# A change to a kernel

A Trainium2 kernel in raw Bass. Each change is traced through the code before it is run; then its result is given, and at the end why.

## The inputs

From the reference program:

~~~python
D_MODEL = 1024
BATCH = 1
SEQ = 512
DEPTH = 1
DEC_BATCH = 1
DEC_SEQ = 64
PAST_LEN = 1024
CHUNK = 64
EPS = 1e-6
WINDOW = 128
A_HEADS = 8
A_KV_HEADS = 2
A_HEAD_DIM = 64
A_GROUP = A_HEADS // A_KV_HEADS
A_WIDTH = A_HEADS * A_HEAD_DIM
A_KV_WIDTH = A_KV_HEADS * A_HEAD_DIM
B_HEADS = 4
B_KEY_DIM = 128
B_VAL_DIM = 128
B_KEY_WIDTH = B_HEADS * B_KEY_DIM
B_WIDTH = B_HEADS * B_VAL_DIM
MIX_WIDTH = A_WIDTH + B_WIDTH
N_IN = A_WIDTH + 2 * A_KV_WIDTH + 2 * B_KEY_WIDTH + 2 * B_WIDTH
N_GROUPS = 4
EXPERTS_PER_GROUP = 4
N_EXPERTS = N_GROUPS * EXPERTS_PER_GROUP
TOP_K = 2
D_EXPERT = 256
kernel_name = "hybrid_swa_sink_hgrn2_hmoe_stream_step"
_drawn_inputs = setup_inputs
def setup_inputs(seed: int = 0) -> dict:
    key = jax.random.key(seed)
    ks = jax.random.split(key, 24)
    f32 = jnp.float32
    w_hist = min(WINDOW, PAST_LEN)
    nrm = lambda k, shape, scale: jax.random.normal(k, shape, f32) * scale
    return {
        "x_prompt": nrm(ks[0], (BATCH, SEQ, D_MODEL), 1.0),
        "x_sample": nrm(ks[1], (DEC_BATCH, DEC_SEQ, D_MODEL), 1.0),
        "cache_k": nrm(ks[2], (DEPTH, DEC_BATCH, w_hist, A_KV_HEADS, A_HEAD_DIM), 1.0),
        "cache_v": nrm(ks[3], (DEPTH, DEC_BATCH, w_hist, A_KV_HEADS, A_HEAD_DIM), 1.0),
        "state_hgrn": nrm(ks[4], (DEPTH, DEC_BATCH, B_HEADS, B_KEY_DIM, B_VAL_DIM), 0.5),
        "norm1_g": 1.0 + nrm(ks[5], (DEPTH, D_MODEL), 0.05),
        "w_in": nrm(ks[6], (DEPTH, D_MODEL, N_IN), D_MODEL ** -0.5),
        "attn_sink": nrm(ks[7], (DEPTH, A_HEADS), 0.5),
        "lower_bounds": nrm(ks[8], (DEPTH + 1, B_KEY_WIDTH), 0.1),
        "hgrn_norm_g": 1.0 + nrm(ks[9], (DEPTH, B_WIDTH), 0.05),
        "w_o": nrm(ks[10], (DEPTH, MIX_WIDTH, D_MODEL), MIX_WIDTH ** -0.5),
        "norm2_g": 1.0 + nrm(ks[11], (DEPTH, D_MODEL), 0.05),
        "w_router_group": nrm(ks[12], (DEPTH, D_MODEL, N_GROUPS), D_MODEL ** -0.5),
        "b_router_group": nrm(ks[13], (DEPTH, N_GROUPS), 0.01),
        "w_router_expert": nrm(ks[14], (DEPTH, N_GROUPS, D_MODEL, EXPERTS_PER_GROUP), D_MODEL ** -0.5),
        "b_router_expert": nrm(ks[15], (DEPTH, N_GROUPS, EXPERTS_PER_GROUP), 0.01),
        "w_gate": nrm(ks[16], (DEPTH, N_EXPERTS, D_MODEL, D_EXPERT), D_MODEL ** -0.5),
        "w_up": nrm(ks[17], (DEPTH, N_EXPERTS, D_MODEL, D_EXPERT), D_MODEL ** -0.5),
        "w_down": nrm(ks[18], (DEPTH, N_EXPERTS, D_EXPERT, D_MODEL), D_EXPERT ** -0.5),
        "final_norm_g": 1.0 + nrm(ks[19], (D_MODEL,), 0.05),
    }
def setup_inputs(seed=0):
    import zlib
    import numpy as np
    out = dict(_drawn_inputs(seed))
    spreads = {}
    factors = {'attn_sink': 5.756, 'b_router_group': 4.888, 'b_router_expert': 8.0}
    for name, (base, spread) in spreads.items():
        noise = np.random.default_rng([zlib.crc32(name.encode()), seed]).standard_normal(out[name].shape)
        drawn = base * np.exp(spread * noise) if base else spread * noise
        out[name] = __import__('jax').numpy.asarray(drawn.astype(out[name].dtype))
    for name, factor in factors.items():
        out[name] = (out[name] * factor).astype(out[name].dtype)
    return out
~~~

## The kernel

This version passes the check below. Parts that the changes do not touch are left out, as marked.

~~~python
from contextlib import ExitStack
import numpy as np
import concourse.bass as bass
from concourse import mybir
ALU = mybir.AluOpType
ACT = mybir.ActivationFunctionType
AX = mybir.AxisListType
F32 = mybir.dt.float32
F32R = mybir.dt.float32r
I32 = mybir.dt.int32
P = 128
D = 1024
KC = D // P
# ... lines 14 to 18 left out
NCHUNK = TOK // CHUNK
# ... lines 20 to 34 left out
AHEAD = UNROLL
# ... lines 36 to 43 left out
EARLY = NCHUNK + 2
# ... lines 45 to 57 left out
def program(nc, io):
    ctx = ExitStack()
    with ctx:
# ... lines 61 to 95 left out
        before = place("before", [P, NT, NE])
# ... lines 97 to 261 left out
            sem(n) for n in ("out_ready", "x2_ready", "ssq2_ready", "rstd2_ready", "h2_ready"))
        h2_stored = sems("h2_stored", NT)
        h2_turned, h2T_act, h2T_dve, logits_ready, logits_taken = (
            sem(n) for n in ("h2_turned", "h2T_act", "h2T_dve", "logits_ready", "logits_taken"))
        route_diff, route_exp, picks_ready, rank_ready, hot_ready, slots_ready = (
            sem(n) for n in ("route_diff", "route_exp", "picks_ready", "rank_ready", "hot_ready", "slots_ready"))
        over_hot_ready, over_slots_ready, over_ready = (
            sem(n) for n in ("over_hot_ready", "over_slots_ready", "over_ready"))
        k_stored, v_stored = sem("k_stored"), sem("v_stored")
        table_ready, steer_ready, xg_clear = sem("table_ready"), sem("steer_ready"), sem("xg_clear")
        expert_in, down_in = sems("expert_in", UNROLL), sems("down_in", UNROLL)
        gathered, stored = sems("gathered", UNROLL), sems("stored", 2)
        col_copied, dma_cleared = sem("col_copied"), sem("dma_cleared")
        x_turned_a, x_turned_b, xT_act, xT_dve, gu_ready, silu_ready, hh_ready = (
            sem(n) for n in ("x_turned_a", "x_turned_b", "xT_act", "xT_dve", "gu_ready", "silu_ready", "hh_ready"))
        hh_turned, hhT_ready, y_ready, y_act, y_dve = (
            sem(n) for n in ("hh_turned", "hhT_ready", "y_ready", "y_act", "y_dve"))
        gu_hi_done, gu_lo_done, gates_ready = sem("gu_hi_done"), sem("gu_lo_done"), sem("gates_ready")
        pair_in = [sems(f"pair_in{i}_", NT) for i in range(2)]
        sum_ready, ssq3_ready, rstd3_ready, final_ready = (
            sem(n) for n in ("sum_ready", "ssq3_ready", "rstd3_ready", "final_ready"))
        out_stored = sem("out_stored")
        groups = []
        for t in range(NT):
            groups.append(("f", t, "act"))
        groups += [("k", 0, "dve"), ("k", 1, "dve")]
        groups += [("v", 0, "act"), ("v", 1, "act")]
        groups += [("q", 2 * m, "dve") for m in range(GROUP)]
        first_filler = len(groups)
        groups += [("q", 2 * m + 1, "dve") for m in range(GROUP)]
        groups += [("i", t, "act") for t in range(NT)]
        groups += [("b", i, "dve") for i in range(2 * BH)]
        groups += [("g", t, "act") for t in (NT - 1, 0, 1, 2, 3)]
        ring_of = {"f": 0, "k": 1, "v": 1, "q": 2, "i": 3, "b": 4, "g": 5}
        emptied = {}
        count = {"act": 0, "dve": 0}
        for n, (_, _, who) in enumerate(groups):
            count[who] += 1
            emptied[n] = (who, count[who])
        last_of = {}
        for n, (kind, _, _) in enumerate(groups):
            last_of[ring_of[kind]] = n
        of_kind = {kind: [n for n, g in enumerate(groups) if g[0] == kind] for kind in ring_of}
        def wait_emptied(eng, kinds):
            for who, s in (("act", proj_act), ("dve", proj_dve)):
                last = [emptied[n][1] for k in kinds for n in of_kind[k] if emptied[n][0] == who]
                if last:
                    eng.wait_ge(s, max(last))
        late_q = of_kind["q"][GROUP:]
        slots = [late_q[0:2], late_q[2:4]] + [[n] for n in of_kind["i"]] + [of_kind["b"][2 * m:2 * m + 2] for m in range(BH)] + \
                [[n] for n in of_kind["g"]]
        assert len(slots) >= NCHUNK + 2
        def w_slot(k):
            return wo_raw if k == len(W_GROUPS) + 1 else ring[:, k % RING, :, :]
        def w_loaded(k):
            return 48 if k >= len(W_GROUPS) else 16
        def w_columns(k):
            return W_GROUPS[k][1] if k < len(W_GROUPS) else 512
        def w_high(k, c):
            if k >= len(W_GROUPS):
                return wo_chunks[(k - len(W_GROUPS)) * KC + c]
            return w_hi[k % RING][:, c, 0:w_columns(k)]
        def w_raw(k, c):
            raw = w_slot(k)[:, c, 0:w_columns(k)]
            if k < len(W_GROUPS) and W_GROUPS[k][0] == Q0:
                return raw.rearrange("p (b m d) -> p m b d", b=KV, m=GROUP)
            return raw
        def w_low(k):
            return w_lo_q if k < len(W_GROUPS) and W_GROUPS[k][0] == Q0 else w_lo[k % RING]
        def w_split(k, v):
            if k < len(W_GROUPS) and W_GROUPS[k][0] == Q0:
                return v.rearrange("p (m b d) -> p m b d", b=KV, m=GROUP)
            return v
        def h_lo(c):
            return (hT_lo_a, hT_lo_b)[c // (KC // 2)][:, c % (KC // 2), :]
        splits = {3: (4, 0, 4), 4: (4, 4, KC), 8: (5, 0, 4), 9: (5, 4, KC),
                  EARLY + 2: (len(W_GROUPS), 0, 3), EARLY + 3: (len(W_GROUPS), 3, 6)}
        halved = [n for n, (kind, t, _) in enumerate(groups) if kind in "fig" and t == NT - 1]
        assert rows_of(NT - 1) == DEC and 2 * DEC == P
        out_half = kf[0:DEC, 0, :]
        def half_home(n):
            return {"f": logf, "i": vf, "g": gg}[groups[n][0]][0:DEC, NT - 1, :]
        def bank(b, n=512):
            return ps[:, b, 0:n]
        def turned_bank(t):
            return 0 if t == NT - 1 else 2
        def rank_cols(t):
            return ps[:, 6, (t - NT + 1) * NE:(t - NT + 2) * NE] if t >= NT - 1 else ps[:, 4, t * NE:(t + 1) * NE]
        def tok(t):
            return slice(t * P, t * P + rows_of(t))
        first = 0
        block = ctx.enter_context(nc.Block())
        @block.sync
        def _(sp):
            def store_out(t):
                sp.wait_ge(final_ready, t + 1)
                dst = io["y_p"][tok(t), :] if t < PROMPT_TILES else io["y_s"]
                sp.dma_start(dst, pair[0:rows_of(t), t, 0:D]).then_inc(out_stored, 16)
            def w_group(k):
                if k < len(W_GROUPS):
                    a, n = W_GROUPS[k]
                    sp.dma_start(w_slot(k)[:, :, 0:n],
                                 io["w_in"][:, a:a + n].rearrange("(c p) n -> p c n", p=P)).then_inc(w_in[k], 16)
                else:
                    cols = slice(512 * (k - len(W_GROUPS)), 512 * (k - len(W_GROUPS)) + 512)
                    att = io["w_o"][0:HEADS * HD, cols].rearrange("(b m d) n -> b d m n", b=KV, m=GROUP)
                    for b in range(KV):
                        sp.dma_start(w_slot(k)[b * HD:(b + 1) * HD, 0:GROUP, :], att[b]).then_inc(w_in[k], 16)
                    sp.dma_start(w_slot(k)[:, GROUP:KC, :],
                                 io["w_o"][HEADS * HD:, cols].rearrange("(h p) n -> p h n", p=P)).then_inc(w_in[k], 16)
            sp.dma_start(g1_rows, io["g1"].rearrange("(c p) -> c p", p=P)).then_inc(gains_in, 16)
            for t in range(NT):
                src = io["x_p"][tok(t), :] if t < PROMPT_TILES else io["x_s"]
                sp.dma_start(x_first[0:rows_of(t), t, :], src).then_inc(x_in[t], 16)
                if t == 0:
                    for part in range(2):
                        rows = slice(part * KC // 2, (part + 1) * KC // 2)
                        sp.dma_start(w_slot(0)[:, rows, :], io["w_in"][:, F0:F0 + BW].rearrange(
                            "(c p) n -> p c n", p=P)[:, rows, :]).then_inc(w_first[part], 16)
                if t == 1:
                    sp.dma_start(lb_t[:, :], io["lower"].rearrange("a k -> (a k)").partition_broadcast(P)).then_inc(
                        lb_in, 16)
            w_group(1)
            for b in range(KV):
                sp.dma_start(sink_bc[b * CHUNK:(b + 1) * CHUNK, :],
                              io["sink"][b * GROUP:(b + 1) * GROUP].partition_broadcast(CHUNK)).then_inc(small_in, 16)
            sp.dma_start(ng_bc[:, :], io["ng"].partition_broadcast(P)).then_inc(small_in, 16)
            sp.dma_start(w_route[:, :, 0:NG], io["w_rg"].rearrange("(c p) g -> p c g", p=P)).then_inc(small_in, 16)
            for g in range(NG):
                sp.dma_start(w_route[:, :, NG + g * EPG:NG + (g + 1) * EPG],
                              io["w_re"][g].rearrange("(c p) e -> p c e", p=P)).then_inc(small_in, 16)
            sp.dma_start(b_route[:, 0:NG], io["b_rg"].partition_broadcast(P)).then_inc(small_in, 16)
            sp.dma_start(b_route[:, NG:NG + NE], io["b_re"].rearrange("g e -> (g e)").partition_broadcast(P)).then_inc(
                small_in, 16)
            sp.dma_start(kout[:, 0, :], io["cache_k"]).then_inc(ck_in, 16)
            sp.dma_start(V[:, 4, :], io["cache_v"]).then_inc(cv_in, 16)
            sp.dma_start(io["k_win_s"][0:CHUNK, :], io["cache_k"][CHUNK:WINDOW, :]).then_inc(out_stored, 16)
            sp.dma_start(io["v_win_s"][0:CHUNK, :], io["cache_v"][CHUNK:WINDOW, :]).then_inc(out_stored, 16)
            for k in range(RING, len(W_GROUPS) + 2):
                sp.wait_ge(proj_ready, last_of[min(k - RING, len(W_GROUPS) - 2)] + 1)
                w_group(k)
                if k == 3:
                    sp.wait_ge(v_ready, NT)
                    sp.dma_start(io["v_win_p"], V[:, PROMPT_TILES - 1, :]).then_inc(v_stored, 16)
                    sp.dma_start(io["v_win_s"][CHUNK:WINDOW, :], V[0:DEC, 5, :]).then_inc(v_stored, 16)
            sp.wait_ge(kout_ready, 1)
            sp.dma_start(io["k_win_p"], kout[:, 0, :]).then_inc(k_stored, 16)
            sp.dma_start(io["k_win_s"][CHUNK:WINDOW, :], kout[0:DEC, 1, :]).then_inc(k_stored, 16)
            sp.dma_start(g2_bc[:, :], io["g2"].partition_broadcast(P)).then_inc(gains_in, 16)
            sp.dma_start(s_sample[:, :].rearrange("k (h v) -> k h v", h=BH),
                         io["state"].rearrange("h k v -> k h v")).then_inc(s_in, 16)
# ... lines 413 to 478 left out
        def _(pool):
# ... lines 480 to 489 left out
            def rstd(which, t, n, scale, waited, signal, src=None, dst=None, rows=P):
                pool.wait_ge(waited, t + 1)
                src = stats[:, which, t:t + 1] if src is None else src
                dst = stats[:, which + 3, t:t + 1] if dst is None else dst
# ... lines 494 to 590 left out
            for s in range(UNROLL):
                following = s + 1 + AHEAD
                if s < UNROLL - 1:
                    pool.wait_ge(x_turned_b, s + 2)
                    gather(following % UNROLL, table_tok[:, following:following + 1])
# ... lines 596 to 628 left out
        def _(act):
# ... lines 630 to 673 left out
                    ins = act.activation(vT[:, t * HALF:(t + 1) * HALF], bank(b, HALF), ACT.Copy)
                elif kind == "i":
                    ins = act.activation(vf[0:rows_of(t), t, :], ps[0:rows_of(t), b, :], ACT.Copy, scale=scale)
                else:
                    ins = act.activation(gg[0:rows_of(t), t, :], ps[0:rows_of(t), b, :], ACT.Silu, scale=scale)
                ins.then_inc(proj_act, 1)
            first_squares(0)
            h_high(0)
            act.wait_ge(dve_consts, 1)
            high(0, 0, 4)
            high(0, 4, KC)
            h_high(1)
            first_squares(1)
            first_squares(2)
            act.wait_ge(lb_diff, 1)
            act.activation(lb_t[:, :], lb_t[:, :], ACT.Exp).then_inc(lb_exp, 1)
            h_high(2)
            for n in range(first_filler):
                if groups[n][2] == "act":
                    empty(n)
                kind, index, _ = groups[n]
                if kind == "f" and index < 2:
                    h_high(3 + index)
                    first_squares(3 + index)
                if (kind, index) == ("f", 2):
                    high(1, 0, KC)
                if kind == "v":
                    high(2, index * KC // 2, (index + 1) * KC // 2)
                if (kind, index) == ("q", 2):
                    act.wait_ge(v_turned, 1)
                    for tile in range(PROMPT_TILES):
                        act.activation(V[:, tile, :], ps[:, 7, tile * P:(tile + 1) * P], ACT.Copy,
                                       scale=stats[:, 3, tile:tile + 1]).then_inc(v_ready, 1)
                    act.activation(V[0:DEC, 5, :], ps[0:DEC, 6, 0:KVW], ACT.Copy,
                                   scale=stats[0:DEC, 3, NT - 1:NT]).then_inc(v_ready, 1)
                if (kind, index) == ("q", 4):
                    high(3, 0, KC)
                if groups[n][0] == "k" and groups[n][1] == 1:
                    for t in range(NT):
                        act.wait_ge(f_ready, t + 1)
                        act.activation(logf[0:rows_of(t), t, :], logf[0:rows_of(t), t, :], ACT.Ln).then_inc(logf_ready, 1)
            def exps(c):
                lo, hi, _, _ = window(c)
                par = c % 2
                act.wait_ge(negm_ready, c + 1)
                act.activation(small[:, 3, par, :], small[:, 2, par, :], ACT.Exp)
                for m in range(GROUP):
                    last = act.activation(s_buf[:, par, m, lo:hi], s_buf[:, par, m, lo:hi], ACT.Exp,
                                          bias=small[:, 1, par, m:m + 1], accum_out=small[:, 4, par, m:m + 1])
                last.then_inc(exp_done, 1)
            def pt_before(c):
                act.wait_ge(p_turned, c + 1)
                act.wait_ge(pv_done, c - 1)
                act.activation(pt[:, c % 2, 0, :], bank(4), ACT.Copy).then_inc(pt_act, 1)
            def cum_exps(t):
                r = rows_of(t)
                qin, kin, qex, _, kdec, _ = hgrn_buffers(t)
                act.wait_ge(cum_ready, t + 1)
                if t:
                    act.wait_ge(rec_sum, t)
                cums = ps[:, 2:4, :].rearrange("p b (h w t) -> p (b h) w t", h=2, w=2)
                act.activation(qin[:, :, 0:r], cums[:, :, 0, 0:r], ACT.Exp).then_inc(cum_exp, 1)
                act.activation(kin[:, :, 0:r], cums[:, :, 0, 0:r], ACT.Exp, scale=-1.0).then_inc(cum_exp, 1)
                act.activation(qex[:, :, 0:r], cums[:, :, 1, 0:r], ACT.Exp).then_inc(cum_exp, 1)
                act.activation(kdec[0:r, :, :], ps[0:r, 5, :].rearrange("p (h k) -> p h k", h=BH),
                               ACT.Exp).then_inc(cum_exp, 1)
            def rec_squares(t):
                r = rows_of(t)
                act.wait_ge(rec_sum, t + 1)
                for h in range(BH):
                    cols = slice(h * BK, (h + 1) * BK)
                    last = act.activation(logf[0:r, t, cols], ps[0:r, 5, cols], ACT.Square,
# ... lines 746 to 754 stand in the diff
                for n in fill:
                    if groups[n][2] == "act":
                        empty(n)
                if has_before(s - 1) and s - 1 < NCHUNK:
                    pt_before(s - 1)
                if s < NCHUNK:
                    exps(s)
                if s in splits:
                    high(*splits[s])
            def second_norm(t):
                act.wait_ge(x2_ready, 2 * t + 2)
                r = rows_of(t)
                if t >= 2:
                    act.wait_ge(h2_stored[t - 2], 16)
                    act.wait_ge(h2_turned, t - 1)
                act.activation(h2[0:r, t % 2, :], x[0:r, t, :], ACT.Square,
                               accum_out=stats[0:r, 1, t:t + 1]).then_inc(ssq2_ready, 1)
            def h2T_half(t):
                act.wait_ge(h2_turned, t + 1)
                act.activation(h2T[:, 0:512], bank(turned_bank(t)), ACT.Copy).then_inc(h2T_act, 1)
            def mix_high(t):
                r = rows_of(t)
                act.wait_ge(rec_turned, t + 1)
                act.activation(mix_hi[:, BH:KC, 0:r], bank(6).rearrange("p (h t) -> p h t", h=BH)[:, :, 0:r],
                               ACT.Copy).then_inc(mix_hi_done, 1)
                act.activation(mix_hi[:, 0:BH, 0:r], mixT[:, 0:BH, tok(t)], ACT.Copy).then_inc(mix_hi_done, 1)
            def logf_high(t):
                r = rows_of(t)
                act.wait_ge(cum_ready, t)
                act.activation(logf_parts[0:r, 0, :], logf[0:r, t, :], ACT.Copy).then_inc(logf_ready, 1)
            for t in range(1, NT):
                mix_high(t - 1)
                if t == 1:
                    high(len(W_GROUPS), 6, KC)
                else:
                    second_norm(t - 2)
                cum_exps(t)
                if t < NT - 1:
                    logf_high(t + 1)
                if t == 1:
                    high(len(W_GROUPS) + 1, 0, KC)
                else:
                    h2T_half(t - 2)
                rec_squares(t)
            mix_high(NT - 1)
            second_norm(NT - 2)
            h2T_half(NT - 2)
            for half in range(2):
                act.wait_ge(out_ready, 2 * (NT - 1) + half + 1)
                if half:
                    act.wait_ge(x2_ready, 2 * (NT - 1) + 1)
                act.activation(out_half, ps[DEC:P, half, :], ACT.Copy).then_inc(half_copied, 1)
            second_norm(NT - 1)
            h2T_half(NT - 1)
            def x_high(s, half):
                act.wait_ge((x_turned_a, x_turned_b)[half], s + 1)
                act.activation(xT_hi[:, 4 * half:4 * half + 4, :], bank(1 + half).rearrange("p (c t) -> p c t", c=4),
                               ACT.Copy).then_inc(xT_act, 1)
            def gu_high(slot, first, last):
                for q in range(first, last):
                    act.activation(gu_hi[slot % 2][:, :, 2 * q:2 * q + 2, :], we_gu[slot][:, :, 2 * q:2 * q + 2, :],
                                   ACT.Copy).then_inc(gu_hi_done, 1)
            act.wait_ge(expert_in[0], 32)
            gu_high(0, 0, KC // 2)
            act.wait_ge(route_diff, 1)
            act.activation(rb[:, :, :], rb[:, :, :], ACT.Exp).then_inc(route_exp, 1)
            x_high(0, 0)
            x_high(0, 1)
            act.wait_ge(expert_in[1], 32)
            gu_high(1, 0, KC // 2)
            act.sem_inc(y_act, 2)
            def first_of_next(i, half):
# ... lines 827 to 832 left out
            def split_ahead(slot, i, half):
# ... lines 834 to 837 left out
                elif slot == UNROLL - 1 and i is first:
# ... lines 839 to 869 left out
        def _(dve):
# ... lines 871 to 888 left out
            def low(k, first, last):
                n = w_columns(k)
                for c in range(first, last):
                    dve.wait_ge(w_hi_done, KC * k + c + 1)
                    out, hi = w_split(k, w_low(k)[:, c, 0:n]), w_split(k, w_high(k, c)).bitcast(F32)
                    if k < len(W_GROUPS) and W_GROUPS[k][0] == Q0:
                        for b in range(KV):
                            ins = dve.scalar_tensor_tensor(out[:, :, b, :], w_raw(k, c)[:, :, b, :], g1_col[:, c:c + 1],
                                                           hi[:, :, b, :], ALU.mult, ALU.subtract)
                    elif k < len(W_GROUPS):
                        ins = dve.scalar_tensor_tensor(out, w_raw(k, c), g1_col[:, c:c + 1], hi, ALU.mult, ALU.subtract)
                    else:
                        ins = dve.tensor_tensor(out, w_raw(k, c), hi, ALU.subtract)
                    ins.then_inc(w_lo_done, 1)
# ... lines 903 to 906 left out
            low(0, 0, KC)
# ... lines 908 to 938 left out
            low(1, 0, KC)
# ... lines 940 to 966 left out
            for n in range(first_filler):
                if groups[n][2] == "dve":
                    empty(n)
                if groups[n][:2] == ("k", 1):
                    gate_f(NT - 1)
                    low(2, 0, KC)
                if groups[n][:2] == ("q", 6):
                    low(3, 0, KC)
# ... lines 975 to 1084 left out
                dve.wait_ge(rstd2_ready, t + 1)
                if t == 0:
                    dve.wait_ge(gains_in, 32)
                if t >= 2:
                    dve.wait_ge(h2_stored[t - 2], 16)
                    dve.wait_ge(h2_turned, t - 1)
                dve.scalar_tensor_tensor(h2[0:r, t % 2, :], x[0:r, t, :], stats[0:r, 4, t:t + 1], g2_bc[0:r, :],
                                         ALU.mult, ALU.mult).then_inc(h2_ready, 1)
            def h2T_half(t):
                dve.wait_ge(h2_turned, t + 1)
                dve.tensor_copy(h2T[:, 512:1024], bank(turned_bank(t) + 1)).then_inc(h2T_dve, 1)
            def take_logits(t):
                r = rows_of(t)
                dve.wait_ge(logits_ready, t + 1)
                if t == 0:
                    dve.wait_ge(small_in, ALL_SMALL)
                    dve.wait_ge(consts, 2)
                    dve.wait_ge(k_stored, 32)
                    dve.memset(picks[rows_of(NT - 1):P, NT - 1, :, :], 0.0)
                dve.tensor_tensor(logits[0:r, t, :], ps[0:r, 7, 0:NG + NE], b_route[0:r, :],
                                  ALU.add).then_inc(logits_taken, 1)
            scratch = rt[:, :, :].rearrange("p a b -> p (a b)")
            def pick(t):
                r = rows_of(t)
                quads = logits[0:r, t, :].rearrange("p (k j) -> p k j", j=4)
                theirs = quads.unsqueeze(2).to_broadcast([r, 5, 4, 4])
                own = quads.unsqueeze(3).to_broadcast([r, 5, 4, 4])
                above, equal = (scratch[0:r, a * 80:a * 80 + 80].rearrange("p (k i j) -> p k i j", i=4, j=4)
                                for a in range(2))
                place_of = scratch[0:r, 160:180]
                group_is = scratch[0:r, 180:184]
                dve.wait_ge(logits_taken, t + 1)
                dve.tensor_tensor(above, theirs, own, ALU.is_gt)
                chain(dve.tensor_tensor(equal, theirs, own, ALU.is_equal))
                chain(dve.tensor_tensor(equal, equal, lower_j[0:r, :, :].unsqueeze(1).to_broadcast([r, 5, 4, 4]),
                                        ALU.mult))
                chain(dve.tensor_tensor(above, above, equal, ALU.add))
                chain(dve.tensor_reduce(place_of, above.rearrange("p k i j -> p (k i) j"), AX.X, ALU.add))
                chain(dve.tensor_scalar(group_is, place_of[:, 0:4], 0.0, None, ALU.is_equal))
                spread = group_is.unsqueeze(2).to_broadcast([r, NG, EPG])
                places = place_of[:, 4:20].rearrange("p (g e) -> p g e", g=NG)
                for i in range(2):
                    dve.scalar_tensor_tensor(picks[0:r, t, i, :].rearrange("p (g e) -> p g e", g=NG), places, float(i),
                                             spread, ALU.is_equal, ALU.mult)
                chain(dve.scalar_tensor_tensor(both[0:r, t, :].rearrange("p (g e) -> p g e", g=NG), places, 2.0,
                                               spread, ALU.is_lt, ALU.mult))
                if t == 0:
                    dve.tensor_copy(before[:, 1, :], both[:, 0, :]).then_inc(picks_ready, 1)
                elif t < NT - 1:
                    dve.tensor_tensor(before[:, t + 1, :], before[:, t, :], both[:, t, :],
                                      ALU.add).then_inc(picks_ready, 1)
                else:
                    dve.sem_inc(picks_ready, 1)
            def mark_blocks(t):
                r = rows_of(t)
                dve.tensor_tensor(block_hot[0:r, t, :, :, :],
                                  picks[0:r, t, :, :].unsqueeze(2).to_broadcast([r, 2, 2, NE]),
                                  slot_val[0:r, t, :, :].unsqueeze(3).to_broadcast([r, 2, 2, NE]), ALU.mult)
            def mark_slots(t):
                r = rows_of(t)
                mine = scratch[0:r, 0:2 * NE].rearrange("p (i e) -> p i e", i=2)
                dve.wait_ge(rank_ready, (NT - 2, NT - 1, NT + 1)[max(t - NT + 3, 0)])
                chain(dve.tensor_tensor(mine, picks[0:r, t, :, :],
                                        rank_cols(t)[0:r].unsqueeze(1).to_broadcast([r, 2, NE]), ALU.mult))
                chain(dve.tensor_reduce(rk[0:r, t, :], mine, AX.X, ALU.add))
                hot = slot_hot_a[0:r, t, :, :] if t < NT - 1 else slot_hot_b[0:r, :, :]
                dve.tensor_tensor(hot, iota_p[0:r, :].unsqueeze(1).to_broadcast([r, 2, P]),
                                  rk[0:r, t, :].unsqueeze(2).to_broadcast([r, 2, P]), ALU.is_equal).then_inc(hot_ready, 1)
            for s, fill in enumerate(slots):
                if s == EARLY + 1:
                    inner_and_states(0)
                    gain(1)
                if s == EARLY + 2:
# ... lines 1158 to 1163 stand in the diff
                    elif n in halved:
                        add_half(n)
                if s < NCHUNK:
                    softmax_head(s)
                if 1 <= s <= NCHUNK:
                    pt_with(s - 1)
                if 2 <= s < NCHUNK + 2:
                    take_o(s - 2)
                if s == EARLY:
                    chain(dve.memset(hgrn_buffers(0)[3], 0.0))
                    dve.wait_ge(kout_turned, 1)
                    chain(dve.tensor_copy(kout[:, 0, :], ps[:, 6, 0:P]))
# ... lines 1176 to 1182 stand in the diff
                r = rows_of(t)
                mix_lo_t = mix_lo[:, :, 0:r] if t < NT - 1 else mix_hi[:, :, DEC:P]
                dve.wait_ge(mix_hi_done, 2 * t + 1)
                dve.tensor_tensor(mix_lo_t[:, BH:KC, :], bank(6).rearrange("p (h t) -> p h t", h=BH)[:, :, 0:r],
                                  mix_hi[:, BH:KC, 0:r].bitcast(F32), ALU.subtract)
                dve.wait_ge(mix_hi_done, 2 * t + 2)
                dve.tensor_tensor(mix_lo_t[:, 0:BH, :], mixT[:, 0:BH, tok(t)], mix_hi[:, 0:BH, 0:r].bitcast(F32),
                                  ALU.subtract).then_inc(rec_taken, 1)
            def logf_low(t):
                r = rows_of(t)
                dve.wait_ge(logf_ready, NT + t - 1)
                dve.tensor_tensor(logf_parts[0:r, 1, :], logf[0:r, t, :], logf_parts[0:r, 0, :].bitcast(F32),
                                  ALU.subtract).then_inc(f_ready, 1)
            for t in range(1, NT):
                if t >= 2:
                    add_out(t - 2, 1)
                mix_low(t - 1)
                if t == 1:
                    low(len(W_GROUPS), 6, KC)
                    dve.wait_ge(proj_ready, len(groups))
                    chain(dve.memset(hgrn_buffers(1)[3], 0.0))
                operands(t)
                if t == 1:
                    low(len(W_GROUPS) + 1, 0, 4)
                else:
                    make_h2(t - 2)
                inner_and_states(t)
                if t == 1:
                    low(len(W_GROUPS) + 1, 4, KC)
                else:
                    h2T_half(t - 2)
                add_out(t - 1, 0)
                if t < NT - 1:
                    logf_low(t + 1)
                if t >= 2:
                    take_logits(t - 2)
                normed(t)
                if t < NT - 1:
                    gain(t + 1)
                if t >= 2:
                    pick(t - 2)
            add_out(NT - 2, 1)
            mix_low(NT - 1)
            make_h2(NT - 2)
            for t in range(NT - 2):
                mark_blocks(t)
            h2T_half(NT - 2)
            add_out(NT - 1, 0)
            for t in range(NT - 2):
                mark_slots(t)
            take_logits(NT - 2)
            pick(NT - 2)
            mark_blocks(NT - 2)
            add_out(NT - 1, 1)
            make_h2(NT - 1)
            mark_slots(NT - 2)
            h2T_half(NT - 1)
            take_logits(NT - 1)
            pick(NT - 1)
            mark_blocks(NT - 1)
            mark_slots(NT - 1)
            dve.wait_ge(slots_ready, 1)
            dve.tensor_scalar(table_tok[:, 0:NE], ps[:, 5, NE:2 * NE], float(NOWHERE // 2), None,
                              ALU.add).then_inc(table_ready, 1)
            dve.tensor_scalar(table[:, 0:NE], ps[:, 5, 0:NE], float(NOWHERE), None, ALU.add).then_inc(table_ready, 1)
            dve.wait_ge(rank_ready, NT + 1)
            dve.tensor_copy(rank_v[:, 0:NT - 1, :], ps[:, 4, 0:(NT - 1) * NE].rearrange("p (t e) -> p t e", e=NE))
            dve.tensor_copy(rank_v[:, NT - 1:NT + 1, :], ps[:, 6, 0:2 * NE].rearrange("p (t e) -> p t e", e=NE))
            top_g = scratch[:, 0:NT]
            tops = scratch[:, 8:8 + 2 * NT].rearrange("p (t i) -> p t i", i=2)
            chain(dve.tensor_reduce(top_g, logits[:, :, 0:NG], AX.X, ALU.max))
            dve.tensor_tensor(rb[:, :, 0:4], logits[:, :, 0:NG], top_g.unsqueeze(2).to_broadcast([P, NT, 4]), ALU.subtract)
# ... lines 1255 to 1343 left out
            def split_ahead(slot, i, half):
                if slot in (1, 2):
                    gu_low(slot + 1, UNROLL * i + slot + 1, 2 * half, 2 * half + 2)
                elif slot == UNROLL - 1 and i is first:
                    first_of_next(i, half)
                elif slot == UNROLL - 1:
                    with dve.If(i < turns - 1):
                        first_of_next(i, half)
            def take_y(i, slot):
                dve.wait_ge(y_ready, UNROLL * i + slot + 1)
                dve.wait_ge(stored[slot % 2], 16 * (2 * i + slot // 2 + 1))
                dve.tensor_copy(y[:, slot % 2, 512:1024], bank(5 + 2 * (slot % 2))).then_inc(y_dve, 1)
            def group_of_blocks(i):
                for slot in range(UNROLL):
                    s = UNROLL * i + slot
                    split_ahead(slot, i, 0)
                    dve.wait_ge(silu_ready, s + 1)
                    dve.tensor_tensor(hh[:, :], sg[:, :], ps[:, 0, FE:2 * FE], ALU.mult).then_inc(hh_ready, 1)
                    x_low(s + 1, 0)
                    x_low(s + 1, 1)
                    if slot < UNROLL - 1:
                        split_ahead(slot, i, 1)
                    dve.wait_ge(hh_turned, s + 1)
                    dve.tensor_copy(hhT[:, slot % 2, :, :], ps[:, 3, 0:2 * P].rearrange("p (c t) -> p c t", c=2)
                                    ).then_inc(hhT_ready, 1)
                    if i is first and slot in (0, 3):
                        (weights if slot == 0 else steering)()
                    if slot == UNROLL - 1:
                        split_ahead(slot, i, 1)
                    if slot:
                        take_y(i, slot - 1)
                    if i is first and slot == 1:
                        over_marks()
                take_y(i, UNROLL - 1)
            group_of_blocks(first)
            over_table()
            dve.wait_ge(steer_ready, 1)
            turns = dve.value_load(steer[0:1, 0:1], min_val=NE // UNROLL, max_val=BLOCKS // UNROLL)
            with dve.Fori(1, turns) as i:
                group_of_blocks(i)
            def weigh(t):
                r = rows_of(t)
                for i in range(2):
                    dve.wait_ge(pair_in[i][t], 16)
                    dve.scalar_tensor_tensor(x[0:r, t, :], pair[0:r, t, i * D:(i + 1) * D], gates[0:r, i, t:t + 1],
                                             x[0:r, t, :], ALU.mult, ALU.add).then_inc(sum_ready, 1)
                    dve.wait_ge(sum_ready, 2 * t + i + 1)
            def final(t):
                r = rows_of(t)
                dve.wait_ge(rstd3_ready, t + 1)
                dve.scalar_tensor_tensor(pair[0:r, t, 0:D], x[0:r, t, :], stats[0:r, 5, t:t + 1], gf_bc[0:r, :],
                                         ALU.mult, ALU.mult).then_inc(final_ready, 1)
            dve.wait_ge(gates_ready, 1)
            weigh(0)
            weigh(1)
            for t in range(2, NT):
                weigh(t)
                final(t - 2)
            final(NT - 2)
            final(NT - 1)
        @block.tensor
        def _(pe):
            def turn_x(t):
                r = rows_of(t)
                pe.wait_ge(x_in[t], 16)
                if t >= 3:
                    pe.wait_ge(hT_dve, t - 2)
                for c in range(KC):
                    b = 2 + 2 * (t % 3) + c // 4
                    last = pe.transpose(ps[:, b, (c % 4) * P:(c % 4) * P + r], x_first[0:r, t, c * P:(c + 1) * P],
                                        ident[0:r, 0:r])
                last.then_inc(turned, 1)
            def project(n, following=None):
                kind, i, _ = groups[n]
                k = ring_of[kind]
                if n >= 2:
                    who, v = emptied[n - 2]
                    pe.wait_ge(proj_act if who == "act" else proj_dve, v)
                fresh = i == 0 and kind != "v"
# ... lines 1423 to 1429 stand in the diff
                    if kind in "fig":
                        cols = slice(0, 512)
                        h_parts = (hT_hi[:, c, tok(i)], h_lo(c)[:, tok(i)])
                        w_parts = (hi[:, c, cols], lo[:, c, cols])
                        out = ps[0:rows_of(i), b, 0:cols.stop - cols.start]
                        stationary, moving = h_parts, w_parts
                    else:
                        m, half = ("kv".index(kind), i) if kind in "kv" else (i // 2, i % 2)
                        cols, toks = slice(m * P, (m + 1) * P), slice(half * HALF, (half + 1) * HALF)
                        stationary = (hi[:, c, cols], lo[:, c, cols])
                        moving = (hT_hi[:, c, toks], h_lo(c)[:, toks])
                        out = bank(b, HALF)
                    if n in halved:
                        if c:
                            pe.matmul(out, hT_both[:, c, 0:DEC], moving[1], start=False, stop=False)
                        last = pe.matmul(ps[:, b, :], hT_both[:, c, :], moving[0], start=c == 0, stop=c == KC - 1)
                        if c == 0:
                            pe.matmul(out, hT_both[:, c, 0:DEC], moving[1], start=False, stop=False)
                        continue
                    pe.matmul(out, stationary[0], moving[0], start=c == 0, stop=False)
                    pe.matmul(out, stationary[0], moving[1], start=False, stop=False)
                    last = pe.matmul(out, stationary[1], moving[0], start=False, stop=c == KC - 1)
                last.then_inc(proj_ready, 1)
            def stay_busy(n, b=7):
                for _ in range(n):
                    pe.matmul(ps[:, b, 0:P], ident[:, :], ident[:, :], start=True, stop=True)
            pe.wait_ge(consts, 1)
            pe.wait_ge(gains_in, 16)
            pe.transpose(ps[:, 1, 0:KC], g1_rows, ident[0:KC, 0:KC]).then_inc(turned, 1)
            turn_x(0)
            stay_busy(8)
            for t in range(NT):
                pe.wait_ge(hT_dve, t + 1)
                project(t, t + 1 if t < NT - 1 else None)
            pe.wait_ge(ck_in, 16)
            pe.wait_ge(hT_dve, NT)
            pe.wait_ge(dve_consts, 2)
            for t in range(NT):
                r = rows_of(t)
                at_row = ps[:, 6, tok(t)] if t < PROMPT_TILES else ps[:, 5, 0:r]
                pe.matmul(at_row, ones[0:r, :], pt_flat[0:r, t * P:t * P + r], start=True, stop=True)
            pe.transpose(ps[:, 7, 0:P], kout[:, 0, :], ident[:, :]).then_inc(cache_turned, 1)
            for n in range(NT, first_filler):
                project(n)
                if groups[n][:2] == ("q", 0):
                    pe.wait_ge(cache_taken, 1)
                    wait_emptied(pe, "v")
                    for t in range(PROMPT_TILES):
                        pe.transpose(ps[:, 7, t * P:(t + 1) * P], vT[:, tok(t)], ident[:, :])
                    pe.transpose(ps[0:DEC, 6, 0:P], vT[:, tok(NT - 1)], ident[:, :]).then_inc(v_turned, 1)
            def scores(c):
                lo, hi, _, start = window(c)
                pe.wait_ge(qbd_ready, KV * (c + 1))
                if c == 0:
                    wait_emptied(pe, "k")
                    pe.wait_ge(cache_taken, 1)
                else:
                    pe.wait_ge(scores_taken, c)
                for m in range(GROUP):
                    last = pe.matmul(ps[:, 2 + m // 2, (m % 2) * 2 * P + lo:(m % 2) * 2 * P + hi], qbd[:, c % 2, m, :],
                                     kT[:, start:start + hi - lo], start=True, stop=True)
                last.then_inc(scores_ready, 1)
            def turn_p(c):
                pe.wait_ge(p_ready, c + 1)
                if c == 1:
                    pe.wait_ge(dve_consts, 3)
                if c >= 1:
                    pe.wait_ge(pt_dve, c)
                if c >= 3:
                    pe.wait_ge(pt_act, c - 2)
                r = P if c % 2 else CHUNK
                for m in range(GROUP):
                    if has_before(c):
# ... lines 1503 to 1599 left out
            for s, fill in enumerate(slots):
                if s == EARLY:
# ... lines 1602 to 1613 left out
                if s == EARLY:
                    pe.wait_ge(kout_ready, 1)
                    inner(0)
                if s == EARLY + 1:
# ... lines 1618 to 1747 left out
            def group_of_blocks(i):
                for slot in range(UNROLL):
                    s = UNROLL * i + slot
                    following = (slot + 1) % UNROLL
# ... lines 1752 to 1761 left out
                    pe.wait_ge(gathered[following], 16 * (i + (slot + 1) // UNROLL + 1))
                    turn_half(following, 0, x_turned_a)
                    turn_half(following, 1, x_turned_b)
# ... lines 1765 to 1772 left out
                if i is first:
# ... lines 1774 to 1812 left out
~~~

## The check

Each version is built for the chip and then run in the instruction-level simulator with its race detector on. The run must end, and the outputs must be finite and agree with the reference within bounds. A version can fail by a data race, a semaphore race, a deadlock, NaN or inf, wrong values, a read of memory that it has not written, or a refusal by the build. The simulator fills memory that was never written with NaN and refuses most reads of bytes that still belong to an earlier tile.

## Change 1, to the kernel above

~~~diff
--- before.py
+++ after.py
@@ -746,9 +746,10 @@
                                           accum_out=osq[0:r, h:h + 1])
                 last.then_inc(osq_ready, 1)
             for s, fill in enumerate(slots):
-                if s == EARLY:
+                if s == EARLY - 1:
                     wait_emptied(act, "b")
                     act.activation(qf[:, :, :], qf[:, :, :], ACT.Silu).then_inc(qf_ready, 1)
+                if s == EARLY:
                     cum_exps(0)
                 if s == EARLY + 2:
                     rec_squares(0)
@@ -1158,6 +1159,8 @@
                     normed(0)
                 if 1 <= s <= NCHUNK:
                     softmax_tail(s - 1)
+                    if s - 1 in splits:
+                        low(*splits[s - 1])
                 for n in fill:
                     if groups[n][2] == "dve":
                         empty(n)
@@ -1176,7 +1179,7 @@
                     dve.tensor_copy(kout[0:DEC, 1, :], ps[0:DEC, 6, P:2 * P]).then_inc(kout_ready, 1)
                     operands(0)
                     gain(0)
-                if s in splits:
+                if s in splits and s >= EARLY:
                     low(*splits[s])
             chain(dve.memset(logits[:, :, :], 0.0))
             def mix_low(t):
@@ -1423,7 +1426,7 @@
                 b = n % 2
                 hi, lo = w_hi[k % RING], w_low(k)
                 for c in range(KC):
-                    if c == 5 and following is not None:
+                    if c == (2 if n else 5) and following is not None:
                         turn_x(following)
                     if fresh:
                         pe.wait_ge(w_lo_done, KC * k + c + 1)
~~~

### Trace

1. The hunks in order.
 - ACT slot loop: `wait_emptied(act, "b")` and the in-place Silu on `qf` (`qf_ready`) move from `s == EARLY` to `s == EARLY - 1`. `cum_exps(0)` stays at EARLY.
 - DVE slot loop, first part: after `softmax_tail(s - 1)`, for 1 <= s <= NCHUNK, `low(*splits[s - 1])` is added. It touches `w_lo` and `w_lo_done`.
 - DVE slot loop, last part: `low(*splits[s])` now needs `s >= EARLY`.
 - PE `project`: the x transpose of the next tile moves from c == 5 to c == 2 for n > 0. It touches banks 2 to 7, `turned` and `hT_dve`.

2. Constants. The prompt has 512 tokens and the sample 64, so TOK = 576, CHUNK = 64, NCHUNK = 9, EARLY = 11, NT = 5. `slots` holds 2 + 5 + 4 + 5 = 16 entries, s = 0..15. Slots 0 and 1 are late q, 2 to 6 are i, 7 to 10 are b pairs, and 11 to 15 are g.

3. Does the Silu at s = 10 wait for something produced later? Slot 10 is the last b pair. `wait_emptied(act, "b")` waits for `proj_dve` at the last b group. DVE empties slot 10's fill in its own iteration 10. The ACT fill at s = 10 holds no act group, because b groups are all "dve". ACT at s = 10 has no `exps(10)`, since NCHUNK = 9. It has `pt_before(9)` only if `s - 1 < NCHUNK`, and 9 < 9 is false. So after the Silu, ACT owes nothing at s = 10 to DVE.

4. Does DVE need ACT's s = 10 work before emptying b? `splits` has keys 3, 4, 8, 9, 13 and 14, none of them 10. ACT's s = 9 `high(5, 4, KC)` precedes the Silu. PE projects b at slot 10 needing weights k = 4, whose lows come from splits 3 and 4. No cycle arises. The wait names the highest b count, so all eight b groups are emptied before `qf` is overwritten. In slot 11 DVE would read `qf` only after `qf_ready`, as before; the `operands` body is left out, but no earlier DVE reader in slots 0 to 10 is printed.

5. Does ACT's early Silu touch data that the b `empty` writes raw? The b groups hold both q-like banks for `2 * BH` = 8 groups; four slots of two cover them. All are finished by the wait.

6. Order of the lows on DVE. Old: low(4,0,4) at the end of s = 3, low(4,4,8) at the end of s = 4, low(5,0,4) at the end of 8, low(5,4,8) at the end of 9. New: after `softmax_tail(s - 1)` in s = 4, 5, 9 and 10... with 3 -> s = 4, 4 -> s = 5, 8 -> s = 9. For 9 -> s = 10 the guard `1 <= s <= NCHUNK` = 9 fails. And key 9 at s = 9 fails `s >= EARLY`, as 9 < 11.

7. Is low(5, 4, KC) then issued elsewhere? The other printed calls are low(0), low(1), low(2), low(3), low(len(W_GROUPS), 6, KC), and low(len(W_GROUPS) + 1, ...). What is len(W_GROUPS)? `ring_of` goes 0 to 5, with g at ring 5, so it is 6, and EARLY + 2 and + 3 carry k = 6. Keys 13 and 14 pass `s >= EARLY`. Nothing printed issues low for group 5, chunks 4 to 7. DVE's unprinted lines 903 to 966 precede the fillers, where group 5's ring slot is not yet split, so a call there could not be satisfied.

8. The consequence. `w_lo_done` counts one per chunk, in sequence. After low(5,0,4) it stands at 8*5 + 4 = 44. PE `project` for g begins with the group ("g", NT - 1), i = 4; `fresh = i == 0 and kind != "v"`, so that group may carry its own wait in the omitted lines 1429 region. For ("g", 0, ·), fresh is true and PE waits `w_lo_done >= KC * 5 + c + 1`; at c = 4 that is 45.

9. Can 45 arrive otherwise? low(6, 0, 3) on DVE at s = 13 adds 3 increments. It first waits `w_hi_done >= 49`; ACT's high calls are unchanged, so ACT's own count can reach it. DVE reaches s = 13 only after emptying g groups? ("g", t) are "act" groups, and slot 11's fill is ("g", 4), a `halved` group on which DVE runs `add_half`, needing PE's projection of it.

10. How does PE treat slot 11? Group ("g", 4) is the first reader of ring 5. The lines between `hi, lo = ...` and `fresh` show only `if fresh` waiting; i = 4 is not fresh unless thering wait appears, and it does not. It is ordered instead through `emptied[n - 2]`. So this group reads chunks 4 to 7 of `w_lo[5 % RING]` with old contents and does not block. That would be wrong values if the run ended.

11. Next is ("g", 0) in slot 12, which blocks at c = 4 on 45 with the count at 44. ACT's iteration 12 runs `empty(n)` for that group, which needs its projection, so ACT never reaches `high(6, 0, 3)` at s = 13. DVE's `low(6, 0, 3)` waits `w_hi_done` >= 49, ACT's increment. The cycle closes: PE needs DVE, DVE needs ACT, ACT needs PE.

12. Remaining hunks. `low(4, 0, 4)` at s = 4 and `low(4, 4, 8)` at s = 5 precede the slot 7 b groups, and ACT's `high` was issued one slot earlier. In `project`, following = 2, 3, 4 at c = 2: `turn_x(3)` waits `hT_dve` >= 1 and `turn_x(4)` waits >= 2, already met by the loop's `hT_dve, t + 1`. Bank reuse is unchanged: t = 3 uses banks 2 and 3, read for t = 0. It closes.

13. Weighing. The dropped second half of the group 5 split is certain on every schedule. The stale read in slot 11 comes earlier but is ordered and finite, and would only show in outputs the run never completes. The forecast is a hang at the first fresh g projection.

Verdict before the run: it deadlocks (chance of passing: 3 in 100).

### Result

The version read memory that it had not written, or went out of bounds.

~~~text
RuntimeError: Attempt to read data for sbuf tensor w_lo1_106 (id: 63) accessed memory that's potentially conflicting with
  - ring_88 (line 68, 
~~~

## Trying a fix

Steps 7 and 10 found it: `low(5, 4, KC)` is never issued, and ("g", 4) reads without waiting. The message names that read's tensor, w_lo1, as 5 % RING likely gives 1. Number 63 is w_lo1's id; line 68 belongs to `ring`, in a cut list.

~~~diff
--- before.py
+++ after.py
@@ -1160,6 +1160,6 @@
                 if 1 <= s <= NCHUNK:
                     softmax_tail(s - 1)
-                    if s - 1 in splits:
-                        low(*splits[s - 1])
+                if s - 1 in splits and s - 1 < EARLY:
+                    low(*splits[s - 1])
                 for n in fill:
                     if groups[n][2] == "dve":
~~~

Key 9 now runs at s = 10, before DVE empties that slot's b groups. The ("g", 4) projection waits through `emptied[n - 2]` for the first of them, so chunks 4 to 7 are ordered before its reads, and `w_lo_done` can reach 48. ACT issues `high(5, 4, KC)` at s = 9, before its early Silu, so no cycle appears. The main risk is an unprinted reader or alias of `qf` or `w_lo`. Chance of passing: 88 in 100.

The patched version passed the check.

The pass confirms that the missing `low(5, 4, KC)` was the fault; it was not run on a chip. The patch cures it and keeps every hunk, none proven alone. "Without waiting" in the cause is true only of `w_lo_done`: `project` still waits on `emptied[n - 2]`. The value of `RING` is left out, so that part of the cause stayed an inference. No other printed place needs mending.

## Why change 1 failed

A read needs its producer to be issued and ordered before it. The checker's rule refuses most reads of bytes that still belong to another tensor, this matmul's among them. Before the change, DVE ran the second half of the group 5 split at the end of s = 9, ahead of emptying the b groups of slot 10, so the first g projection inherited it.

A chip would be harmed too (not run): the matmul would use bytes that are not group 5's residuals.

The trace in hindsight. Steps 6 to 9 found the dropped call and the right counts. Step 8 wrongly took the lines near 1429 as left out, where a wait for ("g", 4) might stand: the diff prints them, and their only `w_lo_done` wait is under `if fresh`, as step 10 says. Step 10 also found the reader that has no wait of its own on `w_lo_done`, but called its data "old contents", and step 13 called the read "ordered and finite". That was assumed, not checked. Whether `w_lo1` still owned its bytes was never asked, and the possible last writers of those bytes were not listed.

Step 13 then ranked the hang first, although its own order of events had the slot 11 read ahead of the slot 12 wait: `groups += [("g", t, "act") for t in (NT - 1, 0, 1, 2, 3)]` puts the group that is not fresh before the fresh one. The later cycle of step 11 fits the printed waits on PE and DVE, with the bodies of ACT's `empty` and `high` partly or wholly left out, but no run reached it. The patched version does not have it, since all eight group 5 increments are issued.

Step 12 holds: `turn_x(3)` and `turn_x(4)` need `hT_dve` 1 and 2, already reached.

To carry over. When loop work is shifted by an iteration under existing guards, evaluate every table key against both guards. If one producer is lost, rank its first reader, waiting or not, before any later wait that would hang.
